# A change to a kernel

A Trainium2 kernel in Tile. Each change is traced through the code before it is run; then its result is given, and at the end why.

## The inputs

From the reference program:

~~~python
D_MODEL = 1024
BATCH = 1
SEQ = 256
DEPTH = 2
HEAD_DIM = 64
N_MIXERS = 2
MOBA_HEADS = 16
MOBA_BLOCK = 256
MOBA_TOPK = 3
MOBA_Q_CHUNK = 32
DIL_GROUPS = ((128, 1), (512, 4), (2048, 16))
DIL_HEADS_PER_GROUP = 4
DIL_HEADS = DIL_HEADS_PER_GROUP * len(DIL_GROUPS)
DIL_BLOCK = 128
D_FF = 4 * D_MODEL
ROPE_THETA = 10000.0
LN_EPS = 1e-5
DEEPNORM_ALPHA = (2.0 * DEPTH) ** 0.25
DEEPNORM_BETA = (8.0 * DEPTH) ** -0.25
N_LAYERS_A = (DEPTH + N_MIXERS - 1) // N_MIXERS
N_LAYERS_B = DEPTH // N_MIXERS
kernel_name = "hybrid_moba_dilated_sqrelu_deepnorm"
_drawn_inputs = setup_inputs
def setup_inputs(seed: int = 0) -> dict:
    key = jax.random.key(seed)
    ks = jax.random.split(key, 12)
    f32 = jnp.float32
    moba_w = MOBA_HEADS * HEAD_DIM
    dil_w = DIL_HEADS * HEAD_DIM
    x = jax.random.normal(ks[0], (BATCH, SEQ, D_MODEL), f32)
    moba_w_qkv = jax.random.normal(ks[1], (N_LAYERS_A, D_MODEL, 3 * moba_w), f32) * D_MODEL ** -0.5
    moba_w_o = jax.random.normal(ks[2], (N_LAYERS_A, moba_w, D_MODEL), f32) * (moba_w ** -0.5 * DEEPNORM_BETA)
    dil_w_qkv = jax.random.normal(ks[3], (N_LAYERS_B, D_MODEL, 3 * dil_w), f32) * D_MODEL ** -0.5
    dil_w_o = jax.random.normal(ks[4], (N_LAYERS_B, dil_w, D_MODEL), f32) * (dil_w ** -0.5 * DEEPNORM_BETA)
    mlp_w_in = jax.random.normal(ks[5], (DEPTH, D_MODEL, D_FF), f32) * D_MODEL ** -0.5
    mlp_w_out = jax.random.normal(ks[6], (DEPTH, D_FF, D_MODEL), f32) * (D_FF ** -0.5 * DEEPNORM_BETA)
    ln_mix_g = 1.0 + 0.02 * jax.random.normal(ks[7], (DEPTH, D_MODEL), f32)
    ln_mix_b = 0.02 * jax.random.normal(ks[8], (DEPTH, D_MODEL), f32)
    ln_mlp_g = 1.0 + 0.02 * jax.random.normal(ks[9], (DEPTH, D_MODEL), f32)
    ln_mlp_b = 0.02 * jax.random.normal(ks[10], (DEPTH, D_MODEL), f32)
    return {"x": x, "moba_w_qkv": moba_w_qkv, "moba_w_o": moba_w_o,
            "dil_w_qkv": dil_w_qkv, "dil_w_o": dil_w_o,
            "mlp_w_in": mlp_w_in, "mlp_w_out": mlp_w_out,
            "ln_mix_g": ln_mix_g, "ln_mix_b": ln_mix_b,
            "ln_mlp_g": ln_mlp_g, "ln_mlp_b": ln_mlp_b}
def setup_inputs(seed=0):
    import zlib
    import numpy as np
    out = dict(_drawn_inputs(seed))
    spreads = {}
    factors = {}
    for name, (base, spread) in spreads.items():
        noise = np.random.default_rng([zlib.crc32(name.encode()), seed]).standard_normal(out[name].shape)
        drawn = base * np.exp(spread * noise) if base else spread * noise
        out[name] = __import__('jax').numpy.asarray(drawn.astype(out[name].dtype))
    for name, factor in factors.items():
        out[name] = (out[name] * factor).astype(out[name].dtype)
    return out
~~~

## The kernel

This version passes the check below. Parts that the changes do not touch are left out, as marked.

~~~python
from contextlib import ExitStack
import concourse.bass as bass
import concourse.tile as tile
from concourse import mybir
from concourse._compat import with_exitstack
F32 = mybir.dt.float32
F32R = mybir.dt.float32r
BF16 = mybir.dt.bfloat16
AF = mybir.ActivationFunctionType
ALU = mybir.AluOpType
P = 128
S = 256
# ... lines 13 to 19 left out
DEPTH = 2
ALPHA = (2.0 * DEPTH) ** 0.25
# ... lines 22 to 24 left out
HUGE = 3.0e38
# ... lines 26 to 28 left out
ADD_ENG = "DVE"
ORDER0 = "qk-0 qk-1 x-0 v-0 s-0 x-1 qk-2 o-0 s-1 g-0 qk-3 o-1 s-2 b-0 s-3 v-1 t-2 p-3"
HEAD1 = '00'
STEPS = (
    "f1 p2 n42 p3 n53 p4 n64 p5 n75 p6 n86 p7 n97 p8 na8 p9 nb9 pa nca pb ndb pc nec pd nfd pe De z O0 O1 Of",
    "f1 p2 n42 p3 n53 p4 n64 p5 n75 p6 n86 p7 n97 p8 na8 p9 nb9 pa nca pb ndb pc nec pd nfd pe De z O0 O1 Of",
# ... lines 35 to 54 left out
STAGE_PARTS = (
    ((1, 3, NFIRST), ("DVE", "ACT", "ACT"), ((0, 1, "SP"), (2, 3, "ACT"))),
    ((2, NFIRST), ("DVE", "ACT"), ((0, 1, "SP"), (2, 2, "ACT"))),
# ... lines 58 to 62 left out
BEGIN = {"SP": 0.74, "DVE": 0.86, "ACT": 0.76, "POOL": 1.2, "PE": 0.78}
LAT = 0.14
LATS = {("DVE", "DVE"): 0.12, ("DVE", "POOL"): 0.2}
PE_OUT, PE_IN = 0.25, 0.4
PE_COLD = 5.3
ISSUE, FETCH = 0.47, 1.27
# ... lines 69 to 82 left out
class Buf:
# ... lines 84 to 95 left out
    def half(self, i, dtype):
        if (i, dtype) not in self.halves:
            self.halves[i, dtype] = self.pool.at([P, 512], dtype, self.tag, self.place, f"{self.name}_{i}_{dtype.name}", 2048 * i)
        return self.halves[i, dtype]
# ... lines 100 to 105 left out
    def bits(self):
        if "bits" not in self.halves:
            self.halves["bits"] = self.pool.at(self.shape, F32R, self.tag, self.place, self.name + "_bits")
        return self.halves["bits"]
# ... lines 110 to 116 left out
class Op:
    __slots__ = ("n", "eng", "cost", "fn", "preds", "succs", "bufs", "due", "wait", "ready", "end", "xfer", "early", "ahead")
class Plan:
    def __init__(self):
        self.ops = []
        self.caps = {}
        self.queue = {}
        self.first = {}
        self.reused = []
    def buf(self, pool, shape, dtype, tag, cap, name):
        b = Buf(pool, shape, dtype, tag, name)
        self.caps[tag] = cap
        q = self.queue.setdefault(tag, [])
# ... lines 130 to 134 left out
    def op(self, eng, cost, fn, reads=(), writes=(), xfer=0.0, early=0.0, ahead=0.0):
        o = Op()
        o.n, o.eng, o.cost, o.fn, o.xfer = len(self.ops), eng, cost, fn, xfer
        o.early, o.ahead = early, ahead
        o.preds, o.succs, o.bufs = set(), [], set()
        for group, is_write in ((reads, False), (writes, True)):
            for item in group:
                b, key = item if isinstance(item, tuple) else (item, None)
                o.bufs.add(b)
                for k, st in b.state.items():
                    if key is None or k is None or k == key:
                        if st[0] is not None:
                            o.preds.add(st[0])
                        if is_write:
                            o.preds.update(st[1])
                st = b.state.setdefault(key, [None, []])
                if is_write:
                    if key is None:
                        b.state = {None: [o, []]}
                    else:
                        st[0], st[1] = o, []
                else:
                    st[1].append(o)
        o.preds.discard(o)
        for p in o.preds:
            p.succs.append(o)
        for b in o.bufs:
            b.left += 1
            b.ops.append(o)
        self.ops.append(o)
        return o
    def order(self):
# ... lines 167 to 177 left out
        after = {}
# ... lines 179 to 182 left out
        for o in reversed(self.ops):
# ... lines 184 to 189 left out
            if o.due is None:
                o.due = t - o.early
# ... lines 192 to 205 left out
        def start_of(o):
# ... lines 207 to 213 left out
            for tag, bs in need.items():
                q = self.queue[tag]
# ... lines 216 to 226 left out
        while len(done) < total:
            best = None
            for e in engines:
# ... lines 230 to 234 left out
                s, o = min((x for x in lst if x[0] <= first), key=lambda x: (x[1].due + (x[1].cost if x[1].eng != "PE" and x[0] < BURST else 0.0), x[1].n))
# ... lines 236 to 251 left out
            for b in o.bufs:
                if not b.held:
                    b.place = min(slots[b.tag])[1]
                    slots[b.tag].remove(min(slots[b.tag]))
                    self.queue[b.tag].remove(b)
# ... lines 257 to 275 left out
        done.sort(key=lambda x: x[:2])
# ... lines 277 to 284 left out
PLACES = {
    "bst": (0, 96), "mx": (192, 32), "sm": (320, 32), "mv": (448, 32), "rstd": (544, 32), "w": (640, 4096),
# ... lines 287 to 329 left out
LAST_SPANS = (
    ("POOL", 0, 128, (0,), "ACT"), ("DVE", 128, 384, (0,), "SP"), ("DVE", 512, 384, (1, 2), "SP"),
    ("DVE", 896, 128, (2,), "ACT"),
)
PATIENT = {'DVE': 0.1, 'ACT': 0.1}
# ... lines 335 to 358 left out
):
# ... lines 360 to 366 left out
    ps_pool = ctx.enter_context(tc.tile_pool(name="ps", bufs=1, space=bass.MemoryType.PSUM))
# ... lines 368 to 382 left out
    def act(n, aps=0, sbuf=False):
        return n / 1200 + (0.093 if sbuf else 0.055) + 0.093 * aps
    def dve(n, aps=0, fast=False):
        return n / (1920 if fast else 960) + 0.07 + 0.06 * aps
    def dma(dst, src, reads=(), writes=(), nbytes=0, eng="SP"):
        queue = nc.sync if eng == "SP" else nc.scalar
        op(eng, ISSUE, lambda: queue.dma_start(dst(), src), reads, writes, xfer=nbytes)
    def split(n, src, hi, lo, r, whi, wlo, sbuf=False, hi_eng="ACT"):
        if hi_eng == "ACT":
            op("ACT", act(n, sbuf=sbuf), lambda: nc.scalar.activation(hi(), src(), AF.Copy), r, whi)
        else:
            op("DVE", dve(n), lambda: nc.vector.tensor_copy(hi(), src()), r, whi)
        op(
            "DVE", dve(n),
            lambda: nc.vector.tensor_tensor(lo(), src(), f32(hi()), op=ALU.subtract), list(r) + list(whi), wlo,
# ... lines 398 to 408 left out
    class Half:
# ... lines 410 to 416 left out
        def bits(self):
            return self.b.bits[:, self.i * 512 : self.i * 512 + 512]
    def load_w(src, n=1024):
        w = W()
        w.hi, w.lo = w_tile(), w_tile()
        dma(lambda: w.lo.raw[:, :n], src[:, :n], (), [(w.lo, 0)], P * n * 4)
        split(
            n, lambda: w.lo.raw[:, :n], lambda: w.hi.t[:, :n], lambda: w.lo.t[:, :n],
            [(w.lo, 0)], [(w.hi, 0)], [(w.lo, 0)], sbuf=True,
# ... lines 426 to 428 left out
    class Stage:
        def __init__(self, kt):
            self.kt, self.raw, self.hi, self.lo = kt, home(), w_tile(), w_tile()
# ... lines 432 to 437 left out
            for first, last, eng in loads:
                if (kt, first) in BEHIND:
                    n = BEHIND[kt, first]
                    c = slice(self.parts[first][0], self.parts[first][0] + n)
                    op("DVE", dve(n), lambda c=c: nc.vector.memset(self.raw.t[:, c], 0.0), (), [(self.raw, first)])
# ... lines 443 to 449 left out
            for i, (c0, c1) in list(enumerate(self.parts))[1:]:
                src = slice(c0, c1)
                split(
                    c1 - c0, lambda src=src: self.raw.t[:, src], lambda src=src: self.hi.t[:, src],
                    lambda src=src: self.lo.t[:, src], [(self.raw, i)], [(self.hi, i)], [(self.lo, i)], sbuf=True,
                    hi_eng=self.engines[i - 1],
                )
        def load(self, c0, c1, keys, eng):
            c = slice(c0, c1)
# ... lines 459 to 462 left out
        def part(self, j):
            return next(i for i, (c0, c1) in enumerate(self.parts) if c0 <= S + j * P < c1)
        def mms(self, ps, j, term):
            kt, hi, lo = self.kt, self.hi, self.lo
            c = slice(S + j * P, S + j * P + P)
            w, parts = ((hi, (0,)), (hi, (1,)), (lo, (0,)), (hi, (0, 1)))[term]
            side = slice(0, 512) if len(parts) == 2 else slice(S, 512) if (term if FIRST_WIDE else j % 2) else slice(0, S)
# ... lines 470 to 489 left out
    op("DVE", 0.07, lambda: nc.vector.memset(expo.t, -0.5), (), [expo])
    op("DVE", 0.07, lambda: nc.vector.memset(warm.t[:, 0:1], 1.0), (), [(warm, 0)])
# ... lines 492 to 514 left out
    def load_row(i, src):
        t = home()
        def go():
            for c in (slice(0, 512), slice(512, D)):
                nc.sync.dma_start(t.t[:, c], src[i].partition_broadcast(P)[:, c])
        if src is lnb:
            op("SP", ISSUE, go, (), [t], xfer=P * D * 4 * 1.6)
# ... lines 522 to 528 left out
    def mm_wstat_wide(tiles):
        def go_hi(ps, w, kt):
            both = xs[kt // 4].t[:, kt % 4, :, :].rearrange("p h s -> p (h s)")
            mm(ps.t, w.hi.t[:, kt * P : (kt + 1) * P], both, kt == 0, False)
        def go_lo(ps, w, kt):
            mm(ps.t[:, S:], w.lo.t[:, kt * P : (kt + 1) * P], xs[kt // 4].t[:, kt % 4, 0, :], False, kt == KT - 1)
        for ps, w in tiles:
            for kt in range(KT):
                op("PE", 0.2275, lambda a=(ps, w, kt): go_hi(*a), [(w.hi, 0)] + xk(kt, (0, 1)), [ps])
        for ps, w in tiles:
            for kt in range(KT):
                op("PE", 0.12, lambda a=(ps, w, kt): go_lo(*a), [(w.lo, 0)] + xk(kt, (0, 1)), [ps])
    def mm_xstat(ps, ws, m, n, late, ahead=0.0):
        t = slice(m * P, (m + 1) * P)
        per = 1024 // n
        def go(kt, terms, first, last):
            w = ws[kt // per]
            c = slice((kt % per) * n, (kt % per + 1) * n)
            for i, (x_part, w_part) in enumerate(terms):
                mm(
                    ps.t[:, :n], xs[kt // 4].t[:, kt % 4, x_part, t], (w.hi, w.lo)[w_part].t[:, c],
# ... lines 550 to 552 left out
        for terms, first, last in ((((0, 0), third[::-1]), True, False), ((third,), False, True)):
            for kt in range(KT):
                w = ws[kt // per]
                op(
                    "PE", len(terms) * (n / 2400 + 0.0135),
                    lambda kt=kt, terms=terms, first=first, last=last: go(kt, terms, first, last),
                    [((w.hi, w.lo)[i], 0) for i in {t[1] for t in terms}]
# ... lines 560 to 564 left out
    class Cells:
        def __init__(self):
            self.small = list(CELLS)
            self.big = list(BIG)
            self.half = []
        def take(self, dtype, wide=False):
            if wide and not self.half and self.big:
                tag = self.big.pop(0)
                b = mk([P, 1024], F32R, *tag)
                self.half = [(b, 0, tag), (b, 512, None)]
            if wide and self.half:
                b, c0, tag = self.half.pop(0)
# ... lines 577 to 588 left out
    def blocks(hi, lo, n):
        (h, hc, hk), (l, lc, lk) = hi, lo
# ... lines 591 to 594 left out
    def split_to(src, hi, lo, n):
        (t, c0, keys), (h, hc, hk), (l, lc, lk) = src, hi, lo
        split(n, part(t, c0, n), part(h, hc, n), part(l, lc, n), [(t, k) for k in keys], [(h, hk)], [(l, lk)], sbuf=True)
    def spare():
        return mk([P, 512], F32R, "ta", NTA), 0, 0
    def duo_sums(u, cells):
        t, c0, _ = u
# ... lines 602 to 604 left out
        def minus():
            two = lambda ap: ap.rearrange("p (i c) -> p i c", i=2)
            nc.vector.tensor_tensor(
                two(s.t[:, :S]), two(t.t[:, c0 + P : c0 + 3 * P]),
                t.t[:, c0 + 3 * P : c0 + 4 * P].unsqueeze(1).to_broadcast([P, 2, P]), op=ALU.subtract,
            )
        op("DVE", dve(S), minus, [(t, 0), (t, 1)], [(s, 0)])
        tt(P, r2, a22, s3, ALU.add, [(t, 0), (s, 0)], [(s, 1)])
        tt(P, s4, a12, r2, ALU.subtract, [(t, 0), (s, 1)], [(s, 2)])
# ... lines 614 to 619 left out
    def duo_head(pair, single, dma_sums):
        x = w_tile()
        hi, lo, q = single
        xk = [(x, 0), (x, 1)]
        h, l, raw = lambda: hi.half(q, F32R), lambda: lo.half(q, F32R), lambda: lo.half(q, F32)
        dma(lambda: x.raw, pair[:, :1024], (), xk, P * 1024 * 4)
        if dma_sums:
            if X0_ACT:
                op("ACT", act(512, 0, True), lambda: nc.scalar.activation(raw(), x.raw[:, :512], AF.Copy), xk[:1], [(lo, q)])
            else:
                dma(raw, pair[:, :512], (), [(lo, q)], P * 512 * 4)
            op(
                "POOL", 1.2, lambda: nc.gpsimd.dma_start(x.raw, pair[:, 512:1536], accum_op=ALU.add), xk, xk,
                xfer=P * 1024 * 8,
            )
            split(512, raw, h, l, [(lo, q)], [(hi, q)], [(lo, q)], sbuf=True)
        else:
            split(512, lambda: x.raw[:, :512], h, l, xk[:1], [(hi, q)], [(lo, q)], sbuf=True)
        return x, (h, l, [(hi, q), (lo, q)])
    def duo_rest(pair, x, dma_sums, y_dma):
# ... lines 640 to 651 left out
        if not dma_sums:
            tt(512, x0, x0, x1, ALU.add, xk, xk[:1])
            tt(512, x1, x1, y0, ALU.add, xk[1:] + yk[:1], xk[1:])
        if y_dma:
            op("POOL", 1.2, lambda: nc.gpsimd.dma_start(y0(), x0(), accum_op=ALU.add), yk[:1] + xk[:1], yk[:1], xfer=P * 512 * 8)
        else:
            tt(512, y0, y0, x0, ALU.add, yk[:1] + xk[:1], yk[:1])
        tt(512, y1, y1, y0, ALU.add, yk, yk[1:])
# ... lines 660 to 662 left out
    def begins(bank):
        fresh, bank.begun = not bank.begun, True
        return fresh
    def mm_duo(bank, a, w, last):
        ah, al, ak = a
        wh, wl, wk = w
        fresh = begins(bank)
        def go():
            for i, (x, y) in enumerate(((ah, wh), (ah, wl), (al, wh))):
                mm(bank.t, x(), y(), fresh and i == 0, last and i == 2)
        op("PE", 3 * (512 / 2400 + 0.0135), go, ak + wk, [bank])
    def rows_of(ahi, alo, j):
        def get(m):
            t = slice(m * P, (m + 1) * P)
            return (lambda: ahi.t[:, j, t]), (lambda: alo.t[:, j, t]), [(ahi, (j, m)), (alo, (j, m))]
        return get
    def mm_rows(pieces, item, m, behind=()):
# ... lines 680 to 682 left out
        def go():
            a, b = ah(), al()
            for (acc, c0, n), begin in zip(pieces, fresh):
                mm(acc.t[:, :n], a, w.hi.t[:, c0 : c0 + n], begin, False)
                mm(acc.t[:, :n], a, w.lo.t[:, c0 : c0 + n], False, False)
            for acc, c0, n in pieces:
                mm(acc.t[:, :n], b, w.hi.t[:, c0 : c0 + n], False, last)
        op(
            "PE", 3 * sum(p[2] / 2400 + 0.0135 for p in pieces), go,
            [(w.hi, 0), (w.lo, 0), *ak, *behind], [p[0] for p in pieces],
        )
    def tt(n, out_ap, a, b, alu, r, w, eng="DVE", extra=0.0):
        if eng == "DVE":
            op("DVE", dve(n) + extra, lambda: nc.vector.tensor_tensor(out_ap(), a(), b(), op=alu), r, w)
        else:
            op("POOL", n / 480 + 0.17, lambda: nc.gpsimd.tensor_tensor(out_ap(), a(), b(), op=alu), r, w)
    def stt(n, aps, dst, a, s, b, o0, o1, r, w):
        op(
            "DVE", dve(n, aps),
            lambda: nc.vector.scalar_tensor_tensor(dst(), a(), s(), b(), op0=o0, op1=o1), r, w,
        )
    def rotate(xy, ropet):
# ... lines 705 to 709 left out
        for half, ps in enumerate(xy):
# ... lines 711 to 713 left out
            if isinstance(ps, list):
                for i, bank in enumerate(ps):
                    c = slice(i * S, i * S + S)
                    op("ACT", act(S), lambda c=c, b=b, bank=bank: nc.scalar.activation(b.t[:, c], bank.t[:, S:], AF.Copy),
                       [bank], [(b, i)])
                    tt(S, lambda c=c, b=b: b.t[:, c], lambda bank=bank: bank.t[:, :S], lambda c=c, b=b: b.t[:, c], ALU.add,
                       [bank, (b, i)], [(b, i)])
                src = b
            for dst, i in ((a, half), (b, 1 - half)) if src is b else ((b, 1 - half), (a, half)):
                tt(512, lambda dst=dst: pair(dst.t), lambda src=src: pair(src.t), lambda i=i: table(i), ALU.mult,
# ... lines 724 to 727 left out
        for i, (a, b, alu) in enumerate(((xc, ys, ALU.subtract), (yc, xs_, ALU.add))):
            tt(512, lambda a=a: a.t, lambda a=a: a.t, lambda b=b: b.t, alu, [a, b], [a])
            hi, lo = mk([P, 512], F32R, f"q{i}hi", 1), mk([P, 512], F32R, f"q{i}lo", 1)
            split(512, lambda a=a: a.t, lambda hi=hi: hi.t, lambda lo=lo: lo.t, [a], [hi], [lo], sbuf=True)
            out.append((hi, lo))
# ... lines 733 to 738 left out
    for st in stages:
        todo = sorted((st.kt + j > 0, term, j) for term in ((1, 2) if FIRST_WIDE and st.kt else range(3)) for j in range(NFIRST))
        for _, term, j in todo:
            st.mms(first_ps[j if FIRST_WIDE else j // 2], j, 3 if FIRST_WIDE and st.kt and term == 1 else term)
            if st.kt == term == j == 0:
                idle(384, [(st.hi, 1), (xs[0], (0, 0, 0))])
    turns = {"score": 0, "prob": 0}
    def score(qk, spans, more=None):
        banks = [psum("tp") for _ in range(4)]
        def go():
            off = 0
            for m, keys in spans:
                n = keys.stop - keys.start
                for t in range(3):
                    for i, part in enumerate(qk):
                        for h, ps in enumerate(banks):
                            r = slice(32 * h, 32 * h + 32)
# ... lines 756 to 783 left out
    def mask_min(n, dst, src, mask, init, accum, r, w):
        op(
            "DVE", n / 960 + 0.076,
            lambda: nc.vector.tensor_tensor_reduce(
                out=dst(), in0=src(), in1=mask(), scale=-SCALE, scalar=init(), op0=ALU.add, op1=ALU.min,
# ... lines 789 to 792 left out
    def exps(n, e, bias, total, r, w):
        op(
            "ACT", act(n, 2, True),
            lambda: nc.scalar.activation(e(), e(), AF.Exp, bias=bias(), scale=-1.0, accum_out=total()), r, w,
        )
    def recip(sm):
        op("DVE", 0.08, lambda: nc.vector.reciprocal(sm.t, sm.t), [sm], [sm])
    def scale_by(n, e, s, r, w, layer):
        if SCALE_ACT[layer]:
            op("ACT", act(n, 1, True), lambda: nc.scalar.activation(e(), e(), AF.Copy, scale=s()), r, w)
        else:
            op("DVE", dve(n, 1, True), lambda: nc.vector.tensor_scalar(e(), e(), s(), None, op0=ALU.mult), r, w)
    def transposes(ps, pairs, r, ahead=None):
# ... lines 806 to 810 left out
    halves = (slice(0, P), slice(P, S))
    def copy_out(n, ps, tag):
        t = mk([P, 512], F32, tag, NTA if tag == "ta" else 2)
        op("ACT", act(n), lambda: nc.scalar.activation(t.t[:, :n], ps.t[:, :n], AF.Copy), [ps], [t])
        return t
    def weigh(o, v, vc, pt, n, c0, start, stop):
        for h in range(2):
            c = slice(vc + 64 * h, vc + 64 * h + 64)
            mm(o.t[64 * h : 64 * h + 64, c0 : c0 + n], v.t[:, c], pt(h), start, stop)
    def attn_out(o, c0, ahi, alo, j, src, key=None):
        keys = [(j, 0), (j, 1)]
        c = slice(c0, c0 + S)
        view = (lambda ap: ap.rearrange("p (a b c) -> p a b c", a=4, b=4)) if src else (lambda ap: ap)
        split(
            S, (lambda: o.t[:, c].rearrange("p (c b a) -> p a b c", a=4, b=4)) if src else (lambda: o.t[:, c]),
            lambda: view(ahi.t[:, j, :]), lambda: view(alo.t[:, j, :]), [(o, key)],
            [(ahi, k) for k in keys], [(alo, k) for k in keys],
        )
    def pv_causal(pairs, v, cols, ahi, alo, js, tag, homes=("pt0", "pt1")):
        pt0 = []
        for p0, p1, r0, r1 in pairs:
            t0 = psum("tp")
            transposes(
                t0,
                [(h * S, p0[h]) for h in range(2)] + [(h * S + P, lambda h=h, p1=p1: p1[h]()[:, 0:P]) for h in range(2)],
# ... lines 836 to 839 left out
        transposes(
            t1, [((2 * i + h) * P, lambda h=h, p1=x[1]: p1[h]()[:, P:S]) for i, x in enumerate(pairs) for h in range(2)],
# ... lines 842 to 845 left out
        def go():
            for i, c in enumerate(cols):
                weigh(o, v[0], c, lambda h: pt0[i].t[:, h * S : (h + 1) * S], S, i * S, True, False)
                weigh(o, v[1], c, lambda h: pt1.t[:, (2 * i + h) * P : (2 * i + h + 1) * P], P, i * S + P, False, True)
        def after():
            for i, j in enumerate(js):
# ... lines 852 to 854 left out
    def pv_unit(e, vs, ahi, alo, tag, homes=("pt0", "pt1")):
        r = [k for row in e for t in row for k in t.keys]
        pts = []
        for kb in range(2):
            t = psum("tp")
            transposes(
                t, [(h * S + m * P, lambda h=h, m=m, kb=kb: e[m][h].bits[:, kb * P : (kb + 1) * P])
# ... lines 862 to 864 left out
        for gi in (1, 2):
            t = psum("tp")
            c0 = P + gi * P
            transposes(
                t, [(h * S + m * P, lambda h=h, m=m, c0=c0: e[m][h].bits[:, c0 : c0 + P])
                    for h in range(2) for m in range(2)], r,
            )
            pts.append(copy_out(512, t, homes[gi - 1]))
        o = [psum(tag) for _ in range(2)]
        def part(gi):
            v, vc = vs[gi]
            if gi == 0:
                for kb in range(2):
                    weigh(o[0], v[kb], vc, lambda h: pts[kb].t[:, h * S : (h + 1) * S], S, 0, kb == 0, kb == 1)
            else:
                for m in range(2):
                    weigh(
                        o[gi // 2], v[m], vc, lambda h: pts[gi + 1].t[:, h * S + m * P : h * S + (m + 1) * P], P,
                        gi % 2 * S + m * P, True, True,
                    )
        def go():
            for gi in range(NG):
                part(gi)
        def after():
            for gi in range(NG):
                attn_out(o[gi // 2], gi % 2 * S, ahi, alo, gi, False)
        turns["prob"] += 1
        return Visit(1.72, go, [k for v, _ in vs for t in v for k in t.keys] + pts, o, after)
    def evac_v(ps, n, b, m):
        v = Half(b, m)
        op("ACT", act(n), lambda: nc.scalar.activation(v.t[:, :n], ps.t[:, :n], AF.Copy), [ps], v.keys)
        return v
    def act_tiles():
        return mk([P, 4, S], F32R, "ahi", 3), mk([P, 4, S], F32R, "alo", 3)
    def ln_stats(st, ns, guarded=False):
        mv = mk([P, 2], F32, "mv", 3)
        rs = mk([P, 2], F32, "rstd", 3)
        op("DVE", 0.24, lambda: nc.vector.bn_aggr(mv.t, st.t[:, :ns, :]), [st], [mv])
        if guarded:
            op("POOL", 0.98, lambda: nc.gpsimd.tensor_tensor(rs.t[:, 1:2], mv.t[:, 1:2], expo.t, op=ALU.pow),
               [mv, expo], [(rs, 1)])
            return mv, rs
        op("DVE", 0.07, lambda: nc.vector.tensor_scalar(rs.t[:, 0:1], mv.t[:, 1:2], EPS, None, op0=ALU.add),
           [mv], [(rs, 0)])
        op("POOL", 0.98, lambda: nc.gpsimd.tensor_tensor(rs.t[:, 1:2], rs.t[:, 0:1], expo.t, op=ALU.pow),
           [(rs, 0), expo], [(rs, 1)])
        return mv, rs
    def guard(st, i):
        op("DVE", 0.07, lambda: nc.vector.tensor_scalar(st.t[:, i, 2:3], st.t[:, i, 2:3], D * EPS, None, op0=ALU.add),
# ... lines 914 to 920 stand in the diff
        st = mk([P, 4, 6], F32, "bst", 2)
        for bank, c0, n, k in ((right, 512, S, 1), (left, 0, 512, 0)):
            c = slice(c0, c0 + n)
            stt(n, 0, lambda c=c: z.t[:, c], lambda c=c: z.t[:, c], lambda: alpha, lambda bank=bank, n=n: bank.t[:, :n],
                ALU.mult, ALU.add, [(z, k), bank], [(z, k)])
            for i in range(c0 // S, (c0 + n) // S):
                op("DVE", dve(S), lambda i=i: nc.vector.bn_stats(st.t[:, i, :], z.t[:, i * S : (i + 1) * S]),
                   [(z, k)], [(st, i)])
        guard(st, 2)
        op("DVE", dve(S), lambda: nc.vector.bn_stats(st.t[:, 3, :], extra.t[:, :S]), [extra], [(st, 3)])
        mv, rs = ln_stats(st, 4, True)
        for n, keys in ((768, (0, 1)), (S, (2,))):
            c = slice(768, D) if n == S else slice(0, 768)
            src = (lambda: extra.t[:, :S]) if n == S else (lambda c=c: z.t[:, c])
            stt(n, 1, lambda c=c: z.t[:, c], src, lambda: mv.t[:, 0:1], lambda c=c: g.t[:, c], ALU.subtract, ALU.mult,
                [extra if n == S else (z, k) for k in keys] + [mv, g], [(z, k) for k in keys])
        for eng, c0, n, keys, queue in LAST_SPANS:
            c = slice(c0, c0 + n)
            r, w = [(z, k) for k in keys] + [(rs, 1)], [(z, ("out", c0))]
            if eng == "POOL":
                op("ACT", act(n, 1, True), lambda c=c: nc.scalar.activation(z.t[:, c], z.t[:, c], AF.Copy, scale=rs.t[:, 1:2]), r, w)
                op("POOL", 0.1 + n / 320, lambda c=c: nc.gpsimd.tensor_tensor(z.t[:, c], z.t[:, c], b.t[:, c], op=ALU.add), w + [b], w)
# ... lines 943 to 949 stand in the diff
        st = mk([P, 4, 6], F32, "bst", 2)
# ... lines 951 to 973 stand in the diff
                keys = [(n * 4 + j, m) for j in range(4)]
                split(
                    512, lambda ps=ps: ps.t.rearrange("p (j s) -> p j s", j=4), lambda n=n: xs[n].t[:, :, 0, t],
                    lambda n=n: xs[n].t[:, :, 1, t], [ps], [(xs[n], (0, *k)) for k in keys],
                    [(xs[n], (1, *k)) for k in keys],
                )
    def new_acc():
        return [[(psum("acc"), n * 512, 512) for n in range(2)] for _ in range(2)]
    def out_and_ln(acc, items, ntail, gb, last, between, alpha=ALPHA):
        k = len(items) - ntail
        for item in items[:k]:
            for m in range(2):
                mm_rows(acc[m], item, m)
        for m in range(2):
            if last and m == 1:
                left, right = acc[m][0][0], acc[m][1][0]
                extra, c0 = psum("tp"), 512 + S
                z = xtok[1]
                ones = nc.const_aps.tensor
                begun = right.begun
                def claim():
                    op(
                        "PE", 0.11,
                        lambda: mm(extra.t[:, :S], ones(1.0, [P, P], BF16), ones(1.0, [P, S], BF16), True, False), [right], [extra],
                    )
                if begun:
                    claim()
                for n, item in enumerate(items[k:]):
                    mm_rows([(right, 512, S)], item, m)
                    if not n and not begun:
                        claim()
                if begun:
                    stt(S, 0, lambda: extra.t[:, :S], lambda: z.t[:, c0:], lambda: alpha, lambda: right.t[:, S:],
                        ALU.mult, ALU.add, [(z, 1), right], [extra])
                else:
                    op("ACT", act(S, 0, True), lambda: nc.scalar.activation(extra.t[:, :S], z.t[:, c0:], AF.Copy, scale=alpha),
                       [(z, 1)], [extra])
                for item in items[k:]:
                    mm_rows(acc[m][:1], item, m, [right])
                extra.begun = True
                for item in items[k:]:
                    mm_rows([(extra, c0, S)], item, m, [left])
                ln_last(left, right, extra, gb, alpha)
                continue
            for piece in acc[m]:
                for item in items[k:]:
                    mm_rows([piece], item, m)
            if m == 1 and between:
                between()
            ln_half([p[0] for p in acc[m]], m, gb, last, AHEAD["turn"][m], alpha)
    def relu_sq(ps, u, i, eng):
        t, c0, _ = u
        h = part(t, c0 + i * S, S)
        op("ACT", act(S), lambda: nc.scalar.activation(h(), ps.t[:, S:], AF.Copy), [ps], [(t, i)])
        tt(S, h, lambda: ps.t[:, :S], h, ALU.add, [ps, (t, i)], [(t, i)])
        if not i:
            return
        both = [(t, 0), (t, 1)]
        c = part(t, c0, 512)
        if eng == "A":
            op("ACT", act(512, 0, True), lambda: nc.scalar.activation(c(), c(), AF.Relu), both, both)
            op("ACT", act(512, 0, True), lambda: nc.scalar.activation(c(), c(), AF.Square), both, both)
        else:
            stt(512, 0, c, c, lambda: 0.0, c, ALU.max, ALU.mult, both, both)
    def relu_sq_tok(ps, m, ahi, alo):
        r = mk([P, 512], F32, "ta", NTA)
        op("ACT", act(512), lambda: nc.scalar.activation(r.t, ps.t, AF.Relu), [ps], [r])
        op("ACT", act(512, 0, True), lambda: nc.scalar.activation(r.t, r.t, AF.Square), [r], [r])
        pt = psum("tp")
        transposes(pt, [(j * P, lambda j=j: r.bits[:, j * P : (j + 1) * P]) for j in range(4)], [r], AHEAD["square"])
        t = slice(m * P, (m + 1) * P)
        keys = [(j, m) for j in range(4)]
        split(
            512, lambda: pt.t.rearrange("p (j s) -> p j s", j=4), lambda: ahi.t[:, :, t], lambda: alo.t[:, :, t],
            [pt], [(ahi, k) for k in keys], [(alo, k) for k in keys],
        )
    class Mlp:
        def __init__(self, i, last):
            self.i, self.last = i, last
            self.nx = NX[i]
        def head(self):
            i, nx = self.i, self.nx
            self.ws = [[load_w(win[i][c * 4 + j]) for j in range(4)] for c in range(nx)]
            self.chunks = {c: act_tiles() for c in range(nx)}
            self.half(0)
        def half(self, m):
            ps = [psum("tp") for _ in range(self.nx)]
            for c in range(self.nx):
                mm_xstat(ps[c], self.ws[c], m, 512, "x", AHEAD["head"][m])
            for c in range(self.nx):
                relu_sq_tok(ps[c], m, *self.chunks[c])
        def rest(self, between):
            i, nx, chunks = self.i, self.nx, self.chunks
            self.half(1)
            acc = [[None, None], [None, None]]
            def bank(m, n):
# ... lines 1070 to 1081 left out
            def ready(p):
                u, homes = held[p]
                kind = kinds[p]
                if kind in "oO":
                    hi, lo = homes if kind == "O" else (spare(), spare())
                    split_to((*u[:2], (0, 1)), hi, lo, 512)
                    h, l = blocks(hi, lo, 4), None
# ... lines 1089 to 1094 left out
            def firsts(pairs, tag):
                loads = [load_w(win[i][2 * p + k]) for p in pairs for k in (1, 0)]
                size = 1 if tag == "acc" else len(loads)
                for at in range(0, len(loads), size):
                    tiles = [(psum(tag), w) for w in loads[at : at + size]]
                    mm_wstat_wide(tiles)
                    for k, (ps, _) in enumerate(tiles, at):
                        p, half = pairs[k // 2], k % 2
                        n = {"O": 2, "S": 4, "D": 4}.get(kinds[p], 0)
                        if not half:
# ... lines 1105 to 1108 left out
                        relu_sq(ps, held[p][0], half, SQUARES[i][p])
                        if half and n:
# ... lines 1111 to 1119 left out
                    gets = held[p]
                    cells.give(taken[p])
                return gets
            def do_out(p, late):
                for k, get in enumerate(do_pair(p)):
                    final = len(tail) == ntail - 1
                    item = (get, load_w(wout[i][p][:, k * 1024 : k * 1024 + 1024]), final)
                    if late:
                        tail.append(item)
                    else:
                        for m in range(2):
                            mm_rows([bank(m, n) for n in range(2)], item, m)
            heads = {}
            def ahead(p):
                if p not in heads:
                    q = len(heads) % 2
                    if not q:
                        single[0] = [w_tile(), w_tile()]
                    heads[p] = duo_head(wout[i][p], (*single[0], q), kinds[p] == "D")
            def do_duo(p):
                for _ in duos(p):
                    pass
            def duos(p):
                left[0] -= 1
                if not prods:
                    prods.extend(psum("tp") for _ in range(4))
                ahead(p)
                x, w1 = heads[p]
                a11, a12, a22, s1, s2, s3, s4 = do_pair(p)
                w2, w3, w4, w5, w6, w7 = duo_rest(wout[i][p], x, kinds[p] == "D", "%x" % p in Y_DMA[i])
                final = not left[0]
                for k, (b, a, w) in enumerate((
                    (bank(0, 0)[0], a12, w2), (bank(0, 1)[0], s4, w3), (prods[0], a11, w1), (prods[1], s1, w5),
                    (prods[3], s3, w7), (prods[2], s2, w6), (bank(1, 0)[0], a22, w4),
                )):
                    if k == DUO_CUT:
                        yield
                    mm_duo(b, a, w, final and b in prods)
                yield
            def do_mixed(p, q):
                a, b = firsts((p,), "acc"), duos(q)
                for x in MIX:
                    next(a if x == "f" else b)
                for _ in a:
                    pass
                for _ in b:
                    pass
            def combine():
                p1, p5, p6, p7 = prods
# ... lines 1169 to 1184 stand in the diff
                if step == GB_AT:
                    gb = load_gb(2 * i + 1)
                if step == MASK_AT and i == 0:
                    ropes.append(const(rope1, [P, 2, S], "ropet"))
                    late["m1"] = m1 = home()
                    dma(lambda: m1.t.rearrange("p (m c) -> p m c", m=2), mask1, (), [m1], P * 1024 * 4)
                if step[0] == "f":
                    do_first((2 * c, 2 * c + 1), "tp")
                elif step[0] == "g":
                    do_first((c,), "acc")
                elif step[0] == "p":
                    ahead(c)
                elif step[0] in "mn":
                    do_mixed(c, int(step[2], 16))
                elif step[0] in "oO":
                    do_out(c, late_)
                elif step[0] in "sSD":
                    do_duo(c)
                else:
                    combine()
                    late_ = True
            for m in range(2):
                for n in range(2):
                    bank(m, n)
            out_and_ln(acc, tail, len(tail), gb, self.last, between, 1.0)
    def layer0(between):
        attn = [act_tiles() for _ in range(2)]
        V = [None, None]
        def do_v(n):
            ws = [load_w(wv0[n * 4 + j]) for j in range(4)]
            if n == 0:
                late["m0"] = m0 = home()
                dma(lambda: m0.t[:, :S], mask0, (), [m0], P * S * 4)
                raw, late["ident"] = mk([P, 512], F32, "ta", NTA), mk([P, P], F32R, "ident", 1)
                dma(lambda: raw.t[:, :P], ident_in, (), [raw], P * P * 4)
                op("ACT", act(P, 0, True), lambda: nc.scalar.activation(late["ident"].t, raw.t[:, :P], AF.Copy), [raw], [late["ident"]])
            V[n], b = [], home()
            for m in range(2):
                ps = psum("tp" if n == m == 0 else "acc")
                mm_xstat(ps, ws, m, 512, "w")
                V[n].append(evac_v(ps, 512, b, m))
        def softmax(qk, more):
            banks = score(qk, [(1, slice(0, S)), (0, slice(0, P))], more)
            m0 = late["m0"]
            def mask(c):
                return m0.t[:, c]
            pairs = []
            for a in range(2):
                e = home()
                st = mk([P, 4], F32, "mx", 4)
                sm = mk([P, 4], F32, "sm", 4)
                regs = []
                for h in range(2):
                    bank = banks[2 * a + h]
                    regs.append((e, slice(S + h * S, S + (h + 1) * S), bank, slice(0, S), slice(0, S), 2 * h + 1, S))
                    regs.append((e, slice(h * P, (h + 1) * P), bank, slice(S, S + P), slice(P, S), 2 * h, P))
                for e, c, s, sc, mc, i, n in regs:
                    mask_min(
                        n, lambda e=e, c=c: e.t[:, c], lambda s=s, sc=sc: s.t[:, sc], lambda mc=mc: mask(mc),
                        lambda: HUGE, lambda st=st, i=i: st.t[:, i : i + 1], [s, m0], [(e, i), (st, i)],
                    )
                    exps(
                        n, lambda e=e, c=c: e.t[:, c], lambda st=st, i=i: st.t[:, i : i + 1],
                        lambda sm=sm, i=i: sm.t[:, i : i + 1], [(st, i), (e, i)], [(e, i), (sm, i)],
# ... lines 1249 to 1251 left out
            for e, sm, regs in pairs:
# ... lines 1253 to 1255 left out
                p0 = [lambda h=h, e=e: e.bits[:, h * P : (h + 1) * P] for h in range(2)]
                p1 = [lambda h=h, e=e: e.bits[:, S + h * S : S + (h + 1) * S] for h in range(2)]
                out.append((p0, p1, [(e, 0), (e, 2)], [(e, 1), (e, 3)]))
            return out
        def project(g):
            def half(i):
                j = 4 * g + 2 * i
                if j < NFIRST:
                    return lambda: first_ps[j : j + 2] if FIRST_WIDE else first_ps[j // 2]
                return lambda: proj_wide([load_w(wqk0[j + t - NFIRST]) for t in range(2)])
            return rotate([half(0), half(1)], ropes[0])
# ... lines 1267 to 1301 left out
        ps = psum("acc")
# ... lines 1303 to 1307 left out
    def layer1(between):
# ... lines 1309 to 1311 left out
        for step, a in (x.split("-") for x in ORDER1.split()):
# ... lines 1313 to 1323 left out
            elif step == "s":
# ... lines 1325 to 1333 left out
                banks = score(qk.pop(gi), [(m, slice(0, S)) for m in range(2)], visits.pop(0) if visits else None)
                done = []
                for bank, head in zip(banks, HEADS1[4 * gi : 4 * gi + 4]):
                    g, u, h = head // 4, head % 4 // 2, head % 2
                    e, st, sm = units[u]
                    n, c0 = (S, 0) if g == 0 else (P, P + g * P)
                    for m in range(2):
                        i = 2 * h + m
                        off = m * S + (m * P if g else 0)
                        mask_min(
                            n, lambda t=e[m][h], c0=c0, n=n: t.t[:, c0 : c0 + n],
                            lambda bank=bank, off=off, n=n: bank.t[:, off : off + n],
                            lambda m=m, c0=c0, n=n: m1.t[:, m * 512 + c0 : m * 512 + c0 + n],
                            lambda st=st, g=g, i=i: HUGE if g == 0 else st.t[:, g - 1, i : i + 1],
                            lambda st=st, g=g, i=i: st.t[:, g, i : i + 1],
                            [bank, m1] + ([(st, (g - 1, i))] if g else []), [e[m][h].keys[g], (st, (g, i))],
# ... lines 1350 to 1352 left out
                for u, h in done:
                    e, st, sm = units[u]
                    for m in range(2):
                        t, i = e[m][h], 2 * h + m
                        exps(
                            512, lambda t=t: t.t, lambda st=st, i=i: st.t[:, NG - 1, i : i + 1],
                            lambda sm=sm, i=i: sm.t[:, i : i + 1], [*t.keys, (st, (NG - 1, i))], [*t.keys, (sm, i)],
                        )
                for u, h in done:
                    e, st, sm = units[u]
                    c = slice(2 * h, 2 * h + 2)
                    k = [(sm, 2 * h + m) for m in range(2)]
                    op("DVE", 0.08, lambda sm=sm, c=c: nc.vector.reciprocal(sm.t[:, c], sm.t[:, c]), k, k)
# ... lines 1366 to 1393 left out
def _layout(inputs):
# ... lines 1395 to 1433 left out
    for i in range(DEPTH):
        for p, kind in enumerate(kinds_of(i)):
# ... lines 1436 to 1451 left out
    for m in range(2):
        tt = perm[m * P : (m + 1) * P, None]
        c0 = 0
        for win, dil in ((128, 1), (512, 4), (2048, 16)):
            ss = perm[None, :] if dil == 1 else perm[None, m * P : (m + 1) * P]
            dist = tt - ss
# ... lines 1458 to 1470 left out
    data = _layout(inputs)
# ... lines 1472 to 1486 left out
~~~

## The check

Each version is built for the chip and then run in the instruction-level simulator with its race detector on. The run must end, and the outputs must be finite and agree with the reference within bounds. A version can fail by a data race, a semaphore race, a deadlock, NaN or inf, wrong values, a read of memory that it has not written, or a refusal by the build. The simulator fills memory that was never written with NaN and refuses most reads of bytes that still belong to an earlier tile. Tile gives a tile its slot at its first write; tiles of one tag take their slots in the order in which the code first writes them, while other ready work may be reordered; a deadlock over slots is found when the kernel is built.

## Change 1, to the kernel above

~~~diff
--- before.py
+++ after.py
@@ -914,7 +914,7 @@
            [(st, i)], [(st, i)])
     def store(z, m, c, key, early, eng="SP"):
         queue = nc.sync if eng == "SP" else nc.scalar
-        op(eng, ISSUE, lambda: queue.dma_start(out[m * P : (m + 1) * P, c], z.t[:, c]), [(z, key)], (), early=early)
+        op(eng, ISSUE, lambda: queue.dma_start(out[m * P : (m + 1) * P, c], z()), [key], (), early=early)
     def ln_last(left, right, extra, gb, alpha):
         g, b = gb
         z = xtok[1]
@@ -943,7 +943,7 @@
             else:
                 stt(n, 1, lambda c=c: z.t[:, c], lambda c=c: z.t[:, c], lambda: rs.t[:, 1:2], lambda c=c: b.t[:, c],
                     ALU.mult, ALU.add, r + [b], w)
-            store(z, 1, c, ("out", c0), -c0 / 512, queue)
+            store(lambda c=c: z.t[:, c], 1, c, (z, ("out", c0)), -c0 / 512, queue)
     def ln_half(banks, m, gb, last, ahead, alpha):
         g, b = gb
         z = xtok[m]
@@ -951,23 +951,25 @@
         prev = []
         for n, bank in enumerate(banks):
             c = slice(n * 512, (n + 1) * 512)
-            stt(512, 0, lambda c=c: z.t[:, c], lambda c=c: z.t[:, c], lambda: alpha, lambda bank=bank: bank.t,
+            zn = lambda n=n: z.half(n, F32)
+            stt(512, 0, zn, zn, lambda: alpha, lambda bank=bank: bank.t,
                 ALU.mult, ALU.add, [(z, n), bank] + prev, [(z, n)])
-            op("DVE", dve(512), lambda n=n, c=c: nc.vector.bn_stats(st.t[:, n, :], z.t[:, c]), [(z, n)], [(st, n)])
+            op("DVE", dve(512), lambda n=n: nc.vector.bn_stats(st.t[:, n, :], z.half(n, F32)), [(z, n)], [(st, n)])
             prev = [(st, n)]
         mv, rs = ln_stats(st, 2)
         for n in range(2):
             c = slice(n * 512, (n + 1) * 512)
-            stt(512, 1, lambda c=c: z.t[:, c], lambda c=c: z.t[:, c], lambda: mv.t[:, 0:1], lambda c=c: g.t[:, c],
+            zn = lambda n=n: z.half(n, F32)
+            stt(512, 1, zn, zn, lambda: mv.t[:, 0:1], lambda c=c: g.t[:, c],
                 ALU.subtract, ALU.mult, [(z, n), mv, g], [(z, n)])
-            stt(512, 1, lambda c=c: z.t[:, c], lambda c=c: z.t[:, c], lambda: rs.t[:, 1:2], lambda c=c: b.t[:, c],
+            stt(512, 1, zn, zn, lambda: rs.t[:, 1:2], lambda c=c: b.t[:, c],
                 ALU.mult, ALU.add, [(z, n), (rs, 1), b], [(z, n)])
             if last:
-                store(z, m, c, n, 8.0 - n)
+                store(zn, m, c, (z, n), 8.0 - n)
             else:
                 ps = psum("tp")
                 transposes(
-                    ps, [(j * P, lambda k=n * 4 + j: z.bits[:, k * P : (k + 1) * P]) for j in range(4)], [(z, n)],
+                    ps, [(j * P, lambda n=n, j=j: z.half(n, F32R)[:, j * P : (j + 1) * P]) for j in range(4)], [(z, n)],
                     ahead,
                 )
                 t = slice(m * P, (m + 1) * P)
@@ -1169,16 +1171,15 @@
                 z0, z1 = xtok
                 t = mk([P, 512], F32, "ta", NTA)
                 w = lambda x: (lambda: x.t)
-                lo, hi = slice(0, 512), slice(512, 1024)
                 op("ACT", act(512), lambda: nc.scalar.activation(t.t, p1.t, AF.Copy), [p1], [t])
-                stt(512, 0, lambda: z0.t[:, lo], lambda: z0.t[:, lo], lambda: ALPHA, w(p1), ALU.mult, ALU.add, [(z0, 0), p1], [(z0, 0)])
+                stt(512, 0, lambda: z0.half(0, F32), lambda: z0.half(0, F32), lambda: ALPHA, w(p1), ALU.mult, ALU.add, [(z0, 0), p1], [(z0, 0)])
                 tt(512, w(t), w(p6), w(t), ALU.subtract, [p6, t], [t])
-                stt(512, 0, lambda: z0.t[:, hi], lambda: z0.t[:, hi], lambda: ALPHA, w(t), ALU.mult, ALU.add, [(z0, 1), t], [(z0, 1)])
-                tt(512, lambda: z0.t[:, hi], lambda: z0.t[:, hi], w(p5), ALU.subtract, [(z0, 1), p5], [(z0, 1)])
+                stt(512, 0, lambda: z0.half(1, F32), lambda: z0.half(1, F32), lambda: ALPHA, w(t), ALU.mult, ALU.add, [(z0, 1), t], [(z0, 1)])
+                tt(512, lambda: z0.half(1, F32), lambda: z0.half(1, F32), w(p5), ALU.subtract, [(z0, 1), p5], [(z0, 1)])
                 tt(512, w(t), w(p7), w(t), ALU.subtract, [p7, t], [t])
-                for n, (c, alu) in enumerate(((lo, ALU.add), (hi, ALU.subtract))):
-                    stt(512, 0, lambda c=c: z1.t[:, c], lambda c=c: z1.t[:, c], lambda: ALPHA, w(t), ALU.mult, alu, [(z1, n), t], [(z1, n)])
-                tt(512, lambda: z1.t[:, hi], lambda: z1.t[:, hi], w(p5), ALU.subtract, [(z1, 1), p5], [(z1, 1)])
+                for n, alu in enumerate((ALU.add, ALU.subtract)):
+                    stt(512, 0, lambda n=n: z1.half(n, F32), lambda n=n: z1.half(n, F32), lambda: ALPHA, w(t), ALU.mult, alu, [(z1, n), t], [(z1, n)])
+                tt(512, lambda: z1.half(1, F32), lambda: z1.half(1, F32), w(p5), ALU.subtract, [(z1, 1), p5], [(z1, 1)])
             late_ = False
             for step in steps:
                 c = int(step[1], 16) if len(step) > 1 else 0
~~~

### Trace

1. The diff, hunk by hunk.
- `store`: the source becomes a callable `z()` and the read key is passed whole. It touches the output DMA on SP or ACT.
- `ln_last`: the call is adapted and still reads `z.t[:, c]` under key `(z, ("out", c0))`, with `z = xtok[1]`.
- `ln_half`: every `z.t[:, c]` becomes `z.half(n, F32)`. The transposes read `z.half(n, F32R)[:, j*P:(j+1)*P]` in place of `z.bits[:, k*P:(k+1)*P]`. The store reads `zn`. Plan keys `(z, n)` stay.
- `combine`: `z0.t[:, lo/hi]` and `z1.t[:, lo/hi]` become `z0.half(0/1, F32)` and `z1.half(0/1, F32)`. Keys stay.
- No instruction, PSUM bank or pool tag is added or removed.

2. Are the addresses the same? `half` builds `self.pool.at([P, 512], dtype, self.tag, self.place, f"{self.name}_{i}_{dtype.name}", 2048 * i)`. A row of `xtok[m]` holds 1024 fp32, or 4096 bytes. For n=0 the offset is 0, covering columns 0..511. For n=1 the offset is 2048 bytes, covering columns 512..1023. Old transposes: n=0, j=0 gives k=0 and byte 0; n=0, j=3 gives k=3 and byte 1536; n=1, j=3 gives k=7 and byte 3584. New: n=1, j=3 gives 2048 + 384·4 = 3584. The bytes match on every trip.

3. Is the schedule the same? The keys `(z, 0)` and `(z, 1)`, the costs and the `early` values are unchanged, so `Plan.op` draws the same predecessors. `zn = lambda n=n:` binds n at definition. `store` receives `(z, n)` and wraps it as `[key]`, equal to the old `[(z, key)]`. In `ln_last`, `[(z, ("out", c0))]` is also the old list. The emitted order is unchanged.

4. Are the operands legal? `z.half(n, F32)` is an SBUF fp32 [128, 512] operand starting at partition 0, at a multiple of 4 bytes. The DVE ops take one PSUM input at most (`bank.t`, `p1`, `p5`). The store goes from fp32 to `out` as before, so no cast lands on a hardware queue. The transposes read F32R, as `z.bits` did. `half` is called as a method, as `hi.half(q, F32R)` is in `duo_head`. Nothing here breaks a rule.

5. What is new is the names. Before the change each `xtok[m]` had two: `z.t` and `z.bits`. Now it has up to five: `t`, `_0_` and `_1_` in F32, `_0_` and `_1_` in F32R. Each comes from its own `pool.at` call with its own name. The question for each is who writes its bytes under that name before the first read.

6. First trip, layer 0, mixer norm, m=0, n=0. The instruction is `stt(512, 0, zn, zn, alpha, bank.t, mult, add)`, which reads and writes `xtok[0].half(0, F32)`. The residual must already hold x. The load of x into `xtok` (step `x-0` in `ORDER0`) is in lines left out. The diff has no hunk there, so that load writes under the name it used before. The old reader was `z.t`. No printed line writes `xtok[0].half(0, F32)` before this instruction, so the first access under the new name is a read.

7. Do different names alias cleanly? The old code wrote `z.t` and read `z.bits`, a name never written, and it passed. That pair has the same shape, tag, place and offset and differs in dtype only. `load_w` does the same with `w.lo.raw` and `w.lo.t`, and `duo_head` with `lo.half(q, F32)` and `lo.half(q, F32R)`. So equal-extent views of different dtype are shown to work in these uses. The new pair is different: [128, 1024] at offset 0 against [128, 512] at offset 0 or 2048. The body of `pool.at` is left out.

8. How does the printed code treat whole and half names? In `duo_head` the `single` tiles are first written under the half name: `dma(raw, pair[:, :512], ...)`, the ACT copy into `raw()`, or `split(..., h, l, ...)`. `mm_duo` then reads them through `h` and `l` only. No printed line of the old code writes a buffer whole and reads it by `half`. The `Half` class, which needs a half of a whole buffer, slices it: `self.b.bits[:, self.i * 512 : self.i * 512 + 512]`. This separation points to `half` making a tile of its own over the same place. On that reading, the read in step 6 meets bytes that still belong to the whole `xtok[0]` tile, and the simulator refuses such a read.

9. Could a race come first? If the builder tracks the half as a separate tile, it may draw no edge from the x load to the `stt`. The load is early in `ORDER0` and the norm comes after all attention. The bytes still belong to the other tile whatever the timing, so the refused read is certain on that reading. A race report depends on what the detector sees as ordered, and it concerns the same instruction.

10. Later places, briefly. In the layer 0 mixer norm the later ops (`bn_stats`, the two `stt`, the F32R transposes) stay on one extent, written by the first `stt`. `combine` in layer 0 reads halves that `ln_half` wrote, which is consistent. At the last norm the names mix again. `combine` writes `z1.half(1, F32)`, then `out_and_ln` reads `z.t[:, c0:]` with c0 = 768, and `ln_last` reads `z.t[:, c]` for 512..767 and 0..511. Those bytes were last written under the half names. This is a second read across extents, met only if the first survives. Space does not grow, since `place` is reused.

11. Weighing. Addresses, order and legality are unchanged (steps 2 to 4), so a pass needs `pool.at` to treat whole and half views as one tile. The printed lines do not show that. A half name is read with no printed writer under it at the first `ln_half`, and the whole name is read after half writes in `ln_last`. The read of bytes owned by an earlier tile ranks first, a race on the same access second, a build refusal of a tile read before any write third. The forecast is a refused read at the first `stt` of `ln_half` on `xtok[0].half(0, F32)`.

Verdict before the run: it reads memory that it has not written, or goes out of bounds (chance of passing: 20 in 100).

### Result

The version read memory that it had not written, or went out of bounds.

~~~text
RuntimeError: Attempt to read data for sbuf tensor tok_60_0_float32_1438 (id: 229) accessed memory that's potentially conflicting with
  - tok_60_162 (line 375, id: 35)
~~~

## Trying a fix

Steps 6 and 8 found this fault: tok_60_0_float32_1438 is the half-0 float32 name, and tok_60_162 the whole tile, likely the loaded residual. Repair: finish both whole reads before any half is first written; `ln_last`, `out_and_ln` need half names too (step 10).

~~~diff
--- before.py
+++ after.py
@@ -919,30 +919,32 @@
         g, b = gb
         z = xtok[1]
+        def cols(c0, n):
+            return lambda: z.half(c0 // 512, F32)[:, c0 % 512 : c0 % 512 + n]
         st = mk([P, 4, 6], F32, "bst", 2)
         for bank, c0, n, k in ((right, 512, S, 1), (left, 0, 512, 0)):
-            c = slice(c0, c0 + n)
-            stt(n, 0, lambda c=c: z.t[:, c], lambda c=c: z.t[:, c], lambda: alpha, lambda bank=bank, n=n: bank.t[:, :n],
+            stt(n, 0, cols(c0, n), cols(c0, n), lambda: alpha, lambda bank=bank, n=n: bank.t[:, :n],
                 ALU.mult, ALU.add, [(z, k), bank], [(z, k)])
             for i in range(c0 // S, (c0 + n) // S):
-                op("DVE", dve(S), lambda i=i: nc.vector.bn_stats(st.t[:, i, :], z.t[:, i * S : (i + 1) * S]),
+                op("DVE", dve(S), lambda i=i: nc.vector.bn_stats(st.t[:, i, :], cols(i * S, S)()),
                    [(z, k)], [(st, i)])
         guard(st, 2)
         op("DVE", dve(S), lambda: nc.vector.bn_stats(st.t[:, 3, :], extra.t[:, :S]), [extra], [(st, 3)])
         mv, rs = ln_stats(st, 4, True)
-        for n, keys in ((768, (0, 1)), (S, (2,))):
-            c = slice(768, D) if n == S else slice(0, 768)
-            src = (lambda: extra.t[:, :S]) if n == S else (lambda c=c: z.t[:, c])
-            stt(n, 1, lambda c=c: z.t[:, c], src, lambda: mv.t[:, 0:1], lambda c=c: g.t[:, c], ALU.subtract, ALU.mult,
-                [extra if n == S else (z, k) for k in keys] + [mv, g], [(z, k) for k in keys])
+        for c0, n, k in ((0, 512, 0), (512, S, 1), (768, S, 2)):
+            c = slice(c0, c0 + n)
+            src = (lambda: extra.t[:, :S]) if k == 2 else cols(c0, n)
+            stt(n, 1, cols(c0, n), src, lambda: mv.t[:, 0:1], lambda c=c: g.t[:, c], ALU.subtract, ALU.mult,
+                [extra if k == 2 else (z, k), mv, g], [(z, k)])
         for eng, c0, n, keys, queue in LAST_SPANS:
             c = slice(c0, c0 + n)
+            zc = cols(c0, n)
             r, w = [(z, k) for k in keys] + [(rs, 1)], [(z, ("out", c0))]
             if eng == "POOL":
-                op("ACT", act(n, 1, True), lambda c=c: nc.scalar.activation(z.t[:, c], z.t[:, c], AF.Copy, scale=rs.t[:, 1:2]), r, w)
-                op("POOL", 0.1 + n / 320, lambda c=c: nc.gpsimd.tensor_tensor(z.t[:, c], z.t[:, c], b.t[:, c], op=ALU.add), w + [b], w)
+                op("ACT", act(n, 1, True), lambda zc=zc: nc.scalar.activation(zc(), zc(), AF.Copy, scale=rs.t[:, 1:2]), r, w)
+                op("POOL", 0.1 + n / 320, lambda c=c, zc=zc: nc.gpsimd.tensor_tensor(zc(), zc(), b.t[:, c], op=ALU.add), w + [b], w)
             else:
-                stt(n, 1, lambda c=c: z.t[:, c], lambda c=c: z.t[:, c], lambda: rs.t[:, 1:2], lambda c=c: b.t[:, c],
+                stt(n, 1, zc, zc, lambda: rs.t[:, 1:2], lambda c=c: b.t[:, c],
                     ALU.mult, ALU.add, r + [b], w)
-            store(lambda c=c: z.t[:, c], 1, c, (z, ("out", c0)), -c0 / 512, queue)
+            store(zc, 1, c, (z, ("out", c0)), -c0 / 512, queue)
     def ln_half(banks, m, gb, last, ahead, alpha):
         g, b = gb
@@ -952,8 +954,8 @@
         for n, bank in enumerate(banks):
             c = slice(n * 512, (n + 1) * 512)
-            zn = lambda n=n: z.half(n, F32)
-            stt(512, 0, zn, zn, lambda: alpha, lambda bank=bank: bank.t,
-                ALU.mult, ALU.add, [(z, n), bank] + prev, [(z, n)])
-            op("DVE", dve(512), lambda n=n: nc.vector.bn_stats(st.t[:, n, :], z.half(n, F32)), [(z, n)], [(st, n)])
+            held_in = lambda n=n, c=c: z.half(n, F32) if (n, F32) in z.halves else z.t[:, c]
+            stt(512, 0, lambda bank=bank: bank.t, held_in, lambda: alpha, lambda bank=bank: bank.t,
+                ALU.mult, ALU.add, [(z, n), bank] + prev, [bank])
+            op("DVE", dve(512), lambda n=n, bank=bank: nc.vector.bn_stats(st.t[:, n, :], bank.t), [bank], [(st, n)])
             prev = [(st, n)]
         mv, rs = ln_stats(st, 2)
@@ -961,6 +963,6 @@
             c = slice(n * 512, (n + 1) * 512)
             zn = lambda n=n: z.half(n, F32)
-            stt(512, 1, zn, zn, lambda: mv.t[:, 0:1], lambda c=c: g.t[:, c],
-                ALU.subtract, ALU.mult, [(z, n), mv, g], [(z, n)])
+            stt(512, 1, zn, lambda bank=banks[n]: bank.t, lambda: mv.t[:, 0:1], lambda c=c: g.t[:, c],
+                ALU.subtract, ALU.mult, [banks[n], mv, g], [(z, n)])
             stt(512, 1, zn, zn, lambda: rs.t[:, 1:2], lambda c=c: b.t[:, c],
                 ALU.mult, ALU.add, [(z, n), (rs, 1), b], [(z, n)])
@@ -1006,8 +1008,8 @@
                         claim()
                 if begun:
-                    stt(S, 0, lambda: extra.t[:, :S], lambda: z.t[:, c0:], lambda: alpha, lambda: right.t[:, S:],
+                    stt(S, 0, lambda: extra.t[:, :S], lambda: z.half(1, F32)[:, S:], lambda: alpha, lambda: right.t[:, S:],
                         ALU.mult, ALU.add, [(z, 1), right], [extra])
                 else:
-                    op("ACT", act(S, 0, True), lambda: nc.scalar.activation(extra.t[:, :S], z.t[:, c0:], AF.Copy, scale=alpha),
+                    op("ACT", act(S, 0, True), lambda: nc.scalar.activation(extra.t[:, :S], z.half(1, F32)[:, S:], AF.Copy, scale=alpha),
                        [(z, 1)], [extra])
                 for item in items[k:]:
~~~

The first norm reads the whole tile only in its two residual adds, which now write the PSUM banks; the halves are first written after `bn_aggr`, so ownership passes once. Later reads use halves, and the 768-column step of `ln_last`, which crossed both, becomes two. Banks stay live until centring, which may reorder the plan or expose a slot deadlock. Another whole reader in left-out lines would fail. Fp32 PSUM operands keep one PSUM input each. Chance of passing: 72 in 100.

The patched version passed the check.

The run bears out the cause and shows no other fault in the patched version; that version was not run on a chip. The patch cures the fault and keeps the halves, but in all trips of `ln_half` each bank now stays in use until its centring `stt`. Finishing both whole reads before any half is first written sufficed here; loading x under the half names, which would leave no whole read, was not tried. The "loaded residual" is a guess at left-out lines. The `ln_last` and `out_and_ln` hunks are not proven alone.

## Why change 1 failed

The deciding rule comes from the check's description: most reads of bytes that still belong to an earlier tile are refused. A view from `pool.at` under another name is a tile of its own, which owns its bytes only once something has written under its name. Before the change the residual `stt` of `ln_half` read `z.t`, the whole-extent name, and that version passed.

On a chip the bytes at that address hold x once its load has landed. Whether the builder orders the read after the load across two tile names is not settled by the printed code (not run).

The trace in hindsight. The forecast was right, and step 6 decided it. Step 7 is false in one part: `load_w` and `duo_head` do not do the same as `z.bits`. There `split` reads the raw view and writes `w.lo.t` or `lo.half(q, F32R)`, so the second name is written before it is read; of the three examples only `z.bits` is read under a name never written.

The byte counts of step 2 recount correctly (1536, 3584). Step 6 rested on the left-out load of x, and steps 7 and 8 on the left-out `pool.at`; the message settles the doubt about `pool.at`, since half and whole appear as two tensors. It does not show which `xtok[m]` the tile is.

The second fault of step 10, whole-name reads after half writes in `out_and_ln` and `ln_last`, is absent from the patched version, which reads the halves there; its failure alone is not run. The race of step 9 was not reported.

To carry over. When a change reaches a buffer through a new named view of different extent (whole against half) at the same place, list for each name who last wrote its bytes. At each hand-over point, into the new name and back out, check that data still needed is read under the old name and written under the new one (for the transposes here, an equal-extent view of it sufficed) before anything reads the new one.
